# A change to a kernel

A Trainium2 kernel in raw Bass. Each change is traced through the code before it is run; then its result is given, and at the end why.

## The inputs

From the reference program:

~~~python
D_MODEL = 2048
BATCH = 1
SEQ = 256
DEPTH = 2
N_MIXERS = 2
HEAD_DIM = 64
N_HEADS = D_MODEL // HEAD_DIM
SWA_KV_HEADS = 8
SWA_GROUP = N_HEADS // SWA_KV_HEADS
WINDOW = 128
BLOCK = 128
ROPE_THETA = 500000.0
ROT_DIM = HEAD_DIM // 4
D_FF = int(math.ceil((8 * D_MODEL / 3) / 256) * 256)
N_SWA = (DEPTH + 1) // 2
N_FOX = DEPTH // 2
RMS_EPS = 1e-6
kernel_name = "hybrid_swa_sink_fox_swiglu_sandwich"
_drawn_inputs = setup_inputs
def setup_inputs(seed: int = 0) -> dict:
    key = jax.random.key(seed)
    ks = jax.random.split(key, 10)
    f32 = jnp.float32
    x = jax.random.normal(ks[0], (BATCH, SEQ, D_MODEL), f32)
    positions = jnp.broadcast_to(jnp.arange(SEQ, dtype=jnp.int32), (BATCH, SEQ)).astype(jnp.int32)
    norm_gains = 1.0 + 0.05 * jax.random.normal(ks[1], (DEPTH, 4, D_MODEL), f32)
    swa_in_dim = (N_HEADS + 2 * SWA_KV_HEADS) * HEAD_DIM
    swa_w_in = jax.random.normal(ks[2], (N_SWA, D_MODEL, swa_in_dim), f32) * D_MODEL ** -0.5
    swa_sinks = 0.5 * jax.random.normal(ks[3], (N_SWA, N_HEADS), f32)
    swa_w_out = jax.random.normal(ks[4], (N_SWA, N_HEADS * HEAD_DIM, D_MODEL), f32) * (N_HEADS * HEAD_DIM) ** -0.5
    fox_in_dim = 3 * N_HEADS * HEAD_DIM + N_HEADS
    fox_w_in = jax.random.normal(ks[5], (N_FOX, D_MODEL, fox_in_dim), f32) * D_MODEL ** -0.5
    fox_b_f = 2.0 + 0.5 * jax.random.normal(ks[6], (N_FOX, N_HEADS), f32)
    fox_w_out = jax.random.normal(ks[7], (N_FOX, N_HEADS * HEAD_DIM, D_MODEL), f32) * (N_HEADS * HEAD_DIM) ** -0.5
    ffn_w_gate_up = jax.random.normal(ks[8], (DEPTH, D_MODEL, 2 * D_FF), f32) * D_MODEL ** -0.5
    ffn_w_down = jax.random.normal(ks[9], (DEPTH, D_FF, D_MODEL), f32) * D_FF ** -0.5
    return {"x": x, "positions": positions, "norm_gains": norm_gains,
            "swa_w_in": swa_w_in, "swa_sinks": swa_sinks, "swa_w_out": swa_w_out,
            "fox_w_in": fox_w_in, "fox_b_f": fox_b_f, "fox_w_out": fox_w_out,
            "ffn_w_gate_up": ffn_w_gate_up, "ffn_w_down": ffn_w_down}
def setup_inputs(seed=0):
    import zlib
    import numpy as np
    out = dict(_drawn_inputs(seed))
    spreads = {}
    factors = {}
    for name, (base, spread) in spreads.items():
        noise = np.random.default_rng([zlib.crc32(name.encode()), seed]).standard_normal(out[name].shape)
        drawn = base * np.exp(spread * noise) if base else spread * noise
        out[name] = __import__('jax').numpy.asarray(drawn.astype(out[name].dtype))
    for name, factor in factors.items():
        out[name] = (out[name] * factor).astype(out[name].dtype)
    return out
~~~

## The kernel

This version passes the check below. Parts that the changes do not touch are left out, as marked.

~~~python
from contextlib import ExitStack
import concourse.bass as bass
import numpy as np
from concourse import mybir
from concourse.alu_op_type import AluOpType as ALU
F32 = mybir.dt.float32
F32R = mybir.dt.float32r
I32 = mybir.dt.int32
ACT = mybir.ActivationFunctionType
AX = mybir.AxisListType
P = 128
D = 2048
SEQ = 256
NT = SEQ // P
KT = D // P
CH = 512
NC_D = D // CH
DH = 64
NH = D // DH
GH = CH // DH
NG = NH // GH
KV = 8
D_FF = 5632
FG = D_FF // CH
ROT = DH // 4
HALF = ROT // 2
EPS = 1e-6
SCALE = DH ** -0.5
THETA = 500000.0
NEG = -1.0e30
LOWEST = -3.0e38
ON_PE = 1
UT = 16
STEPS = NT * UT
RING = 24
STAGE = 8
PAIR = 2
NSTAGE = STAGE // PAIR
LOOP_UNITS = 3
LT = LOOP_UNITS * UT
SWA_UNITS = 2 + NG
FOX_UNITS = 3 * NG
U_SWA = 0
U_SWA_OUT = U_SWA + SWA_UNITS
U_FFN = [U_SWA_OUT + NC_D, 0]
U_FOX = U_FFN[0] + 3 * FG
U_FOX_OUT = U_FOX + FOX_UNITS
U_FFN[1] = U_FOX_OUT + NC_D
U_END = U_FFN[1] + 3 * FG
STD = dict(scores={6: (0, 1), 22: (2, 3)},
           maxima={6: (0, 1), 8: (2, 3), 22: (4, 5), 24: (6, 7)},
           exps={7: 0, 8: 1, 10: 2, 11: 3, 23: 4, 24: 5, 26: 6, 27: 7},
           scaled={9: 0, 13: 1, 25: 2, 29: 3}, turned={},
           pv={36: (0, 1), 54: (2, 3)}, out={37: 0, 55: 1})
LAST = dict(scores={6: (0, 1), 24: (2,), 31: (3,)},
            maxima={6: (0, 1), 8: (2, 3), 24: (4, 5), 31: (6, 7)},
            exps={7: 0, 8: 1, 10: 2, 11: 3, 25: 4, 26: 5, 32: 6, 33: 7},
            scaled={10: 0, 14: 1, 28: 2, 35: 3},
            turned={15: 0, 17: 1, 19: 2, 21: 3, 31: 4, 33: 5, 38: 6, 40: 7},
            pv={26: (0, 1), 43: (2, 3)}, out={})
FOX = dict(scores={14: (0, 1), 34: (2, 3)},
           maxima={14: (0, 1), 20: (2, 3), 34: (4, 5), 40: (6, 7)},
           exps={15: 0, 16: 1, 21: 2, 22: 3, 35: 4, 36: 5, 41: 6, 42: 7},
           scaled={19: 0, 25: 1, 39: 2, 45: 3}, turned={},
           pv={49: (0,), 60: (1,), 69: (2,), 80: (3,)}, out={61: 0, 81: 1})
FOX_LAST = dict(scores={14: (0, 1), 34: (2, 3)},
                maxima={14: (0, 1), 16: (2, 3), 34: (4, 5), 36: (6, 7)},
                exps={15: 0, 16: 1, 18: 2, 19: 3, 35: 4, 36: 5, 38: 6, 39: 7},
                scaled={17: 0, 21: 1, 37: 2, 41: 3},
                turned={22: 0, 24: 1, 26: 2, 28: 3, 46: 4, 48: 5, 50: 6, 52: 7},
                pv={43: (0, 1), 60: (2, 3)}, out={})
QK_ATTENDED = 22
HP = GH // 2
X0_STEPS = {1: (22, 24, 26, 28), 2: (25, 27, 29, 31), 3: (22, 24, 26, 28)}
X0_REST_STEPS = {1: (24, 26, 28, 30), 2: (27, 29, 31, 32), 3: (24, 26, 28, 30)}
Y_GAIN_STEPS = {2: (23, 28, 30), 4: (23, 27)}
X_STEPS = {1: (8, 11, 14, 18), 2: (9, 12, 14, 18), 3: (8, 11, 14, 18)}
X_REST_STEPS = {1: (10, 13, 16, 20), 2: (10, 13, 15, 19), 3: (10, 13, 16, 20)}
FG_STEPS = dict(split=34, gate=42, copy=44, turn=46, z=48, exp=50, log=52, cumulate=56, read=57)
HIDDEN_TURNED = {(1, 17): (0, 0), (1, 19): (0, 1), (2, 1): (1, 0), (2, 3): (1, 1)}
HIDDEN_HI = {(1, 25): 0, (2, 5): 1}
HIDDEN_LO = {(1, 23): 0, (2, 5): 1}
HIDDEN_LO_LAST = {(1, 23): 0, (2, 9): 1}
Q = 32
KEYS_TURNED = (1, 4, 7, 10)
QUERIES_TURNED = (18, 20)
P_STORED = {12: 0, 16: 1, 28: 2, 32: 3}
P_LOADED = {24: 0, 28: 1, 40: 2, 44: 3}
EARLY_O = {20 + 2 * kp: kp for kp in range(4)}
LATE_O = {0: [(0, 1)], 2: [(1, 1)], 4: [(2, 1)], 5: [(3, 1)], 10: [(4, 0), (4, 1)], 25: [(5, 0), (5, 1)],
          28: [(6, 0), (6, 1)], 44: [(7, 0), (7, 1)]}
LATE_O_FOX = {0: [(0, 1)], 2: [(1, 1)], 4: [(2, 1)], 5: [(3, 1)], 8: [(4, 0), (4, 1)], 10: [(5, 0), (5, 1)],
              14: [(6, 0), (6, 1)], 34: [(7, 0), (7, 1)]}
OUT_PHASES = ((0, 0, 0, 8), (0, 1, 0, 8), (1, 0, 0, 8), (1, 1, 0, 8), (0, 0, 8, 12), (0, 1, 8, 12), (1, 0, 8, 12), (1, 1, 8, 12),
              (0, 0, 12, 16), (0, 1, 12, 16), (1, 0, 12, 16), (1, 1, 12, 16))
OUT_STEPS = [(c, t, j) for c, t, first, end in OUT_PHASES for j in range(first, end)]
OUT_TILES = [(c, j) for c, t, j in OUT_STEPS if t == 0]
def step_order(s, first=False):
    if first:
        return s // 4 % 2, s // 8 * 4 + s % 4
    return s // UT, s % UT
def transposes_in_order():
    number = {}
    def use(*key):
        number[key] = len(number)
    for u in range(SWA_UNITS + 1):
        if u in (1, 3, 4, 5, 6):
            use("qk", {1: 0}.get(u, u - 1), 1)
        if u in (0, 2, 3, 4, 5):
            use("qk", u, 0)
    for c in range(NG):
        use("qk", U_FOX + 3 * c + 1, 1)
    return number
TR = transposes_in_order()
TR_LOOP = TR[("qk", U_FOX + 7, 1)] - TR[("qk", U_FOX + 4, 1)]
def build(nc, x, positions, norm_gains, swa_w_in, swa_sinks, swa_w_out,
          fox_w_in, fox_b_f, fox_w_out, ffn_w_gate_up, ffn_w_down, out):
    with ExitStack() as ctx:
        def sb(name, shape, dt=F32):
            return ctx.enter_context(nc.sbuf_tensor(name, shape, dt))
        def sem(name):
            return ctx.enter_context(nc.semaphore(name))
        ring_hi = sb("ring_hi", [P, RING, CH], F32R)
        ring_lo = sb("ring_lo", [P, RING, CH], F32R)
        stage = sb("stage", [P, STAGE, CH])
        x_sb = sb("x_sb", [P, NT, D])
        a_hi = sb("a_hi", [P, KT, SEQ], F32R)
        a_lo = sb("a_lo", [P, KT, SEQ], F32R)
        ident = sb("ident", [P, P])
        mask = sb("mask", [P, 3, P])
        g_t = sb("g_t", [P, 2 * 4 * KT])
        rope_c = sb("rope_c", [P, NT, ROT])
        rope_s = sb("rope_s", [P, NT, ROT])
        sinks = sb("sinks", [P, NH])
        sinks_p = sb("sinks_p", [P, NH])
        b_f = sb("b_f", [P, NH])
        ones = sb("ones", [P, 1])
        inv_freq = sb("inv_freq", [P, HALF])
        half_pow = sb("half_pow", [P, 1])
        pos_i = sb("pos_i", [P, NT], I32)
        pos_f = sb("pos_f", [P, NT])
        ssq = sb("ssq", [P, NT, NC_D])
        xsq = sb("xsq", [P, NT])
        post_ms = sb("post_ms", [P, NT])
        post_r = sb("post_r", [P, NT])
        pre_ms = sb("pre_ms", [P, NT])
        pre_r = sb("pre_r", [P, NT])
        carrier = sb("carrier", [P, 1])
        row_mx = sb("row_mx", [P, GH, NT])
        neg_mx = sb("neg_mx", [P, GH, NT])
        den = sb("den", [P, GH, NT])
        rden = sb("rden", [P, GH, NT])
        KB = 1024
        arena = sb("arena", [P, 51 * 1024 // 4])
        base = arena.manual_sbuf_range[0] if arena.manual_sbuf_range else nc.lookup_mloc(arena).addr
        base = (base + 127) // 4096 * 4096 + 3968 if base % 4096 > 3968 else base // 4096 * 4096 + 3968
        def at(name, offset, shape, dt=F32):
            return nc.alloc_sbuf_tensor_at(name, shape, dt, offset=base + offset)
        o_t = at("o_t", 0, [P, KT, SEQ])
        stg = at("stg", 16 * KB, [P, NT, CH])
        v_sb = at("v_sb", 20 * KB, [P, NT, CH])
        k_t = at("k_t", 24 * KB, [P, GH // 2, SEQ])
        q_t = at("q_t", 28 * KB, [P, GH // 2, SEQ])
        prob = at("prob", 32 * KB, [P, 4, 3 * P + NT])
        prob_t = at("prob_t", 38 * KB + 256, [P, 4, 3 * P])
        cum_b = at("cum_b", 44 * KB + 256, [P, 4, SEQ])
        p_f = at("p_f", 38 * KB + 256, [P, 2, P // Q, 6, Q])
        p_blocks = at("p_blocks", 12 * KB, [P, P // Q, 6 * Q])
        first_prob_t = at("first_prob_t", 44 * KB + 768, [P, 4, 3 * P])
        first_blocks = [at("first_blocks0", 13 * KB, [P, P // Q, 6 * Q]), at("first_blocks1", 10 * KB, [P, P // Q, 6 * Q])]
        y_sb = at("y_sb", 16 * KB, [P, NT, D])
        g_b = at("g_b", 32 * KB, [P, D])
        h_hi = at("h_hi", 0, [P, 4, SEQ], F32R)
        h_lo = at("h_lo", 4 * KB, [P, 4, SEQ], F32R)
        h_sb = at("h_sb", 8 * KB, [P, NT, CH])
        h_t = at("h_t", 12 * KB, [P, 4, SEQ])
        diag = at("diag", 40 * KB, [P, P])
        ssq_end = at("ssq_end", 41 * KB, [P, NC_D + 1])
        fg_raw = at("fg_raw", 0, [P, KT, NH])
        fg_hl = at("fg_hl", 2 * KB, [P, KT, 2, NH], F32R)
        fg_hi, fg_lo = fg_hl[:, :, 0], fg_hl[:, :, 1]
        tri = at("tri", 6 * KB, [P, P])
        fz = at("fz", 7 * KB, [P, 6, NT, NH])
        z_t = at("z_t", 9 * KB, [2 * NH, SEQ])
        cum_t = at("cum_t", 10 * KB, [NH, SEQ])
        rope_tmp = at("rope_tmp", 44 * KB + 256, [P, GH, ROT])
        gains_in = at("gains_in", 0, [P, P])
        trig = at("trig", 1 * KB, [P, 8, NT, HALF])
        bank = [ctx.enter_context(nc.psum_tensor(f"bank{b}", [P, CH], F32)) for b in range(8)]
        main = bank[0:4]
        o_ps, tr_ps = bank[2], bank[3]
        gate_ps = bank[4:6]
        pt_ps = bank[6]
        xt_ps = bank[6:8]
        x_ps = [bank[b] for b in (6, 7, 4, 5)]
        x_loaded = [sem(f"x_loaded{n}") for n in range(NT * NC_D)]
        gains_loaded, pos_loaded, sinks_loaded, bf_loaded, sinks_turned = (
            sem(n) for n in ("gains_loaded", "pos_loaded", "sinks_loaded", "bf_loaded", "sinks_turned"))
        consts_made, gains_tr, gains_made, trig_step, rope_made = (sem(n) for n in ("consts_made", "gains_tr", "gains_made", "trig_step", "rope_made"))
        ident_made, rope_part = sem("ident_made"), sem("rope_part")
        raw_loaded = [sem(f"raw_loaded{k}") for k in range(NSTAGE)]
        hi_ready, lo_ready, tile_used = sem("hi_ready"), sem("lo_ready"), sem("tile_used")
        proj_done, proj_read, roped = sem("proj_done"), sem("proj_read"), sem("roped")
        tr_done, tr_read, qk_turned = sem("tr_done"), sem("tr_read"), sem("qk_turned")
        scored, row_maxed, maxed, exped = sem("scored"), sem("row_maxed"), sem("maxed"), sem("exped")
        pt_done, pt_read, pv_done = sem("pt_done"), sem("pt_read"), sem("pv_done")
        sink_set, den_inverted, normed, o_read = (sem(n) for n in ("sink_set", "den_inverted", "normed", "o_read"))
        ot_hi = [sem(f"ot_hi{t}") for t in range(NT)]
        ot_lo = [sem(f"ot_lo{t}") for t in range(NT)]
        gate_done, gate_read, up_done, hidden = sem("gate_done"), sem("gate_read"), sem("up_done"), sem("hidden")
        ht_done, ht_last, ht_hi, ht_lo = sem("ht_done"), sem("ht_last"), sem("ht_hi"), sem("ht_lo")
        down_done, y_added, y_squared = sem("down_done"), sem("y_added"), sem("y_squared")
        gb_loaded, post_sum, post_mean, post_rstd = sem("gb_loaded"), sem("post_sum"), sem("post_mean"), sem("post_rstd")
        y_gained, x_new = sem("y_gained"), sem("x_new")
        x_sum = sem("x_sum")
        x_squared, pre_mean, pre_rstd = sem("x_squared"), sem("pre_mean"), sem("pre_rstd")
        xt_done, xt_hi, xt_lo = sem("xt_done"), sem("xt_hi"), sem("xt_lo")
        fg_loaded, fg_hi_made, fg_lo_made, fg_done = sem("fg_loaded"), sem("fg_hi_made"), sem("fg_lo_made"), sem("fg_done")
        zt_read, z_done, z_summed = sem("zt_read"), sem("z_done"), sem("z_summed")
        fz_dve, fz_act, tri_made, cum_done, cum_made, cum_stored = (sem(n) for n in ("fz_dve", "fz_act", "tri_made", "cum_done", "cum_made", "cum_stored"))
        cum_loaded = [sem(f"cum_loaded{k}") for k in range(4)]
        fg_scaled = sem("fg_scaled")
        biased, stored = sem("biased"), sem("stored")
        p_turned, p_stored, pv_pair = sem("p_turned"), sem("p_stored"), sem("pv_pair")
        p_loaded = [sem(f"p_loaded{k}") for k in range(2)]
        first_turned = sem("first_turned")
        first_stored, first_loaded = ([sem(f"first_{name}{k}") for k in range(2)] for name in ("stored", "loaded"))
        diag_made, pe_summed, pe_read, pe_stored = sem("diag_made"), sem("pe_summed"), sem("pe_read"), sem("pe_stored")
        cum_dram = nc.dram_tensor("cum_scratch", (NH, SEQ), F32, kind="Internal").ap()
        p_dram = [nc.dram_tensor(f"p_scratch{m}", (P, 6 * P), F32, kind="Internal").ap() for m in range(HP)]
        first_dram = [nc.dram_tensor(f"first_scratch{m}", (P, 6 * P), F32, kind="Internal").ap() for m in range(HP)]
        def weights(u, i, pr):
            def cols(w, first, row=0):
                return w[row + pr * PAIR * P:row + (pr + 1) * PAIR * P, bass.ds(first, CH)].rearrange("(k p) n -> p k n", p=P)
            n_out, kp = out_chunk(u), pr
            if n_out is not None and n_out < 2:
                n_out, j = OUT_TILES[UT * n_out + PAIR * pr]
                kp = j // PAIR
            if u < U_SWA_OUT:
                c = u - U_SWA
                return cols(swa_w_in[0], D + CH * c if c < 2 else CH * (c - 2))
            if u < U_FFN[0]:
                G, half = divmod(kp, 2)
                w = swa_w_out[0][CH * G:CH * (G + 1), bass.ds(CH * n_out, CH)]
                return [w[row:row + PAIR * DH].rearrange("(m d) n -> d m n", d=DH)
                        for row in (PAIR * DH * half, CH // 2 + PAIR * DH * half)]
            if u < U_FOX or u >= U_FFN[1]:
                layer = 0 if u < U_FOX else 1
                g, part = divmod(u - U_FFN[layer], 3)
                g = g + i
                if part < 2:
                    return cols(ffn_w_gate_up[layer], g * CH + part * D_FF)
                n, k = divmod(pr, 2)
                return ffn_w_down[layer][bass.ds(g * CH + k * PAIR * P, PAIR * P), n * CH:(n + 1) * CH].rearrange(
                    "(k p) n -> p k n", p=P)
            if u < U_FOX_OUT:
                c, part = divmod(u - U_FOX, 3)
                return cols(fox_w_in[0], c * CH + (D, 0, 2 * D)[part] + i * CH)
            return fox_w_out[0][kp * PAIR * P:(kp + 1) * PAIR * P, bass.ds(CH * n_out, CH)].rearrange("(k p) n -> p k n", p=P)
        def loads_before(pair):
            turn = pair // NSTAGE + 1
            in_halves = min(max(turn - U_SWA_OUT * UT // STAGE, 0), NC_D * UT // STAGE)
            return 16 * (turn + in_halves)
        def gain_row(u):
            if u < U_SWA_OUT:
                return 0
            if U_FOX <= u < U_FOX_OUT:
                return 4
            for layer in range(2):
                if U_FFN[layer] <= u < U_FFN[layer] + 3 * FG and (u - U_FFN[layer]) % 3 < 2:
                    return 4 * layer + 2
            return None
        def mixer_unit(u):
            return u - U_SWA if u < U_FFN[0] else SWA_UNITS + NC_D + u - U_FOX
        def wait_stg_turned(eng, u, i, t):
            if u <= U_FOX:
                if u > 0:
                    eng.wait_ge(tr_done, TR[("qk", 5 if u == U_FOX else 0 if u == 2 else u - 1, t)] + 1)
                return
            c, part = divmod(u - U_FOX, 3)
            if part == 0 and t == 1:
                eng.wait_ge(tr_done, TR[("qk", u - 2, 1)] + 1 + TR_LOOP * i)
            else:
                eng.wait_ge(qk_turned, 2 * c + part + 2 * i)
        def tok(t):
            return slice(t * P, (t + 1) * P)
        def col(n):
            return slice(n * CH, (n + 1) * CH)
        def half(h):
            first = (NC_D - 1) * CH + h * CH // 2
            return slice(first, first + CH // 2)
        def whole_program(loop, unit):
            def looped(u, n):
                with loop(n) as i:
                    for part in range(LOOP_UNITS):
                        unit(u + part, i)
            def straight(first, last):
                for u in range(first, last):
                    unit(u, 0)
# ... lines 300 to 306 left out
        def ffn_part(u):
            for layer in range(2):
                if U_FFN[layer] <= u < U_FFN[layer] + 3 * FG:
                    return (layer, *divmod(u - U_FFN[layer], 3))
            return None
        def attended(u):
            if 3 <= u <= 6:
                return u - 3
            if U_FOX <= u < U_FOX_OUT and (u - U_FOX) % 3 == 2:
                return NG + (u - U_FOX) // 3
            return None
        def groups(u, s):
            for v, at_step in ((u - 2, s + 2 * STEPS), (u - 1, s + STEPS), (u, s)):
                G = attended(v)
                if G is not None:
                    tables = (STD, LAST) if G < NG else (FOX, FOX_LAST)
                    yield G, tables[(G + 1) % NG == 0], at_step
        def score_bank(G, h):
            m, a = divmod(h, 2)
            if G == NG - 1 and m >= 2:
                return bank[(5, 7)[a]]
            return bank[((3, 5), (4, 7))[m % 2][a]]
        def out_bank(u, t):
            if u == 1:
                return main[2 + t]
            return bank[3 + t] if out_chunk(u) == 1 else main[t]
        def turn_bank(u, t):
            return bank[4] if (u, t) == (0, 1) else pt_ps
        def columns(t, sink=False):
            first = t * (P + 1)
            return slice(first, first + (t + 1) * P + sink)
        def outputs_read(G, half):
            return 2 * (G - G // NG) + half
        def head_outputs(kp, t):
            if kp // 2 == NG - 1:
                return o_ps[:, :].rearrange("p (k m) -> p k m", k=2)[:, :, tok(t)]
            return o_t[:, 2 * kp:2 * kp + 2, tok(t)]
        def head_slot(G, m, a):
            return 2 * m + a
        def turned_by_dma(G):
            return (G + 1) % NG != 0
        def p_number(G, j):
            return GH * (G // NG) + j
        def turned_columns(G):
            return first_prob_t if G < NG else prob_t
        def holds_qk(u):
            return u in (0, 2, 3, 4, 5)
        def qk_transposed(u, s):
            if u <= 1:
                return [(0, t) for t in range(NT) if (u, s) == (1, 14 + 6 * t)]
            found = []
            if u < U_FOX and holds_qk(u) and s == (24 if attended(u) is None else QK_ATTENDED):
                found.append((u, 0))
            if s == 4 and (holds_qk(u - 1) and not is_v(u) or u >= U_FOX and is_v(u)):
                found.append((u - 1, 1))
            return found
        def qk_copied(u, s):
            late = attended(u) is not None
            return [(v, t) for v, t in qk_transposed(u, s) if t or not late] + [(v, t) for v, t in qk_transposed(u, s - 1) if not t and late]
        def is_v(u):
            return u == 1 or (U_FOX <= u < U_FOX_OUT and (u - U_FOX) % 3 == 2)
        def out_chunk(u):
            if U_SWA_OUT <= u < U_FFN[0]:
                return u - U_SWA_OUT
            if U_FOX_OUT <= u < U_FFN[1]:
                return u - U_FOX_OUT
            return None
        def turned_on_pe(g, t):
            return g == FG - 1 and t == 1
        def hidden_transposed(g, t):
            if turned_on_pe(g, t):
                return xt_ps[t][:, :].rearrange("p (k m) -> p k m", k=4)
            return h_t[:, :, tok(t)]
        def wait_transposed(eng, layer, g, i, t):
            if turned_on_pe(g, t):
                eng.wait_ge(ht_last, layer + 1)
            else:
                eng.wait_ge(ht_done, 2 * (layer * FG + g) - layer + t + 1 + 2 * i)
        def wait_swept(eng, u, i, t, n=0):
            ffn = ffn_part(u)
            if t == 1 and out_chunk(u) == 0:
                eng.wait_ge(tile_used, UT * u + 28)
            elif t == 1:
                eng.wait_ge(tile_used, UT * u + (4 * (n + 1) if ffn and ffn[2] == 2 else UT) + LT * i)
            elif ffn is None:
                eng.wait_ge(proj_done, mixer_unit(u) + 1 + LOOP_UNITS * i)
            elif ffn[2] < 2:
                eng.wait_ge((gate_done, up_done)[ffn[2]], ffn[0] * FG + ffn[1] + 1 + i)
            else:
                eng.wait_ge(down_done, NC_D * (ffn[0] * FG + ffn[1]) + n + 1 + NC_D * i)
        def x_part(b, t, q):
            k = NT * q + t if b == 0 else NC_D * t + q
            return NT * NC_D * b + k, x_ps[k % NC_D]
        def y_gain_count(b, t, q):
            k = NT * q + t if b % 2 else NC_D * t + q
            return 8 * (b - 1) + k + 1
        pt_before, qk_before = {}, {}
        for u in range(U_FFN[1]):
            for s in range(STEPS):
                for G, when, at_step in groups(u, s):
                    if at_step in when["turned"]:
                        qk_before[G, when["turned"][at_step]] = len(pt_before)
                for v, t in qk_transposed(u, s):
                    pt_before[v, t] = len(qk_before)
        ENDS = {U_FFN[0] - 1: 1, U_FOX - 1: 2, U_FFN[1] - 1: 3, U_END - 1: 4}
        block = ctx.enter_context(nc.Block())
        @block.sync
        def _(sp):
            def load_x(t, q):
                sp.dma_start(x_sb[:, t, col(q)], x[0, tok(t), col(q)]).then_inc(x_loaded[2 * q + t], 16)
            def store_probabilities(G, m):
                sp.wait_ge(first_turned, HP * G + m + 1)
                if G > 0:
                    sp.wait_ge(first_loaded[m % 2], 64 * (2 * (G - 1) + m // 2 + 1))
                sp.dma_start(first_dram[m], first_blocks[m % 2][:, :, :].rearrange("p b r -> p (b r)")).then_inc(first_stored[m % 2], 16)
            def load_probabilities(G, m):
                sp.wait_ge(first_stored[m % 2], 16 * (2 * G + m // 2 + 1))
                if G > 0 or m > 1:
                    sp.wait_ge(pv_done, 2 * G + m // 2)
                blocks = first_dram[m].rearrange("(a j) (b r) -> b j a r", a=P // Q, b=P // Q)
                for b in range(P // Q):
                    sp.dma_start(p_f[Q * b:Q * (b + 1), m % 2, :, :, :].rearrange("p a n i -> p a (n i)"), blocks[b]).then_inc(first_loaded[m % 2], 16)
            def carry_probabilities(u, pr):
                v, s = (u - 1, 4 * pr - 12) if pr > 2 else (u - 2, 4 * pr + 20)
                for G in range(NG - 1):
                    at_step = STEPS * (v - 3 - G) + s
                    if at_step in P_STORED:
                        store_probabilities(G, P_STORED[at_step])
                    if at_step in P_LOADED:
                        load_probabilities(G, P_LOADED[at_step])
            def unit(u, i):
                for pr in range(UT // PAIR):
# ... lines 439 to 470 left out
        def _(act):
# ... lines 472 to 486 left out
            def x_heads(b, t, q):
                n, ps = x_part(b, t, q)
                act.wait_ge(xt_done, n + 1)
                nc.scalar.activation(a_hi[:, 4 * q:4 * q + 4, tok(t)],
                                     ps[:, :].rearrange("p (k m) -> p k m", k=4), ACT.Identity).then_inc(xt_hi, 1)
            def x_squares(b, t):
                act.wait_ge(xt_done, x_part(b, t, NC_D - 1)[0] + 1)
                nc.scalar.activation(y_sb[:, t, :], x_sb[:, t, :], ACT.Square, accum_out=xsq[:, t:t + 1]).then_inc(x_squared, 1)
            def chunk_squares(t, q):
                nc.scalar.activation(y_sb[:, t, col(q)], x_sb[:, t, col(q)], ACT.Square,
                                     accum_out=ssq[:, t, q:q + 1]).then_inc(x_squared, 1)
# ... lines 498 to 519 left out
            def exponentials(G, i, j):
                n = GH * G + j
                act.wait_ge(maxed, n + 1 + GH * i)
                sink = G < NG
                if sink:
                    act.wait_ge(sink_set, HP * G + j // 2 + 1)
                b = j % 4
                for t in range(NT):
                    cols = columns(t, sink)
                    last = nc.scalar.activation(prob[:, b, cols], prob[:, b, cols], ACT.Exp, bias=neg_mx[:, j, t:t + 1],
                                                accum_out=den[:, j, t:t + 1])
                last.then_inc(exped, 1)
            def read_probabilities(G, i, j):
                act.wait_ge(pt_done, p_number(G, j) + 1)
                nc.scalar.activation(turned_columns(G)[:, j % 4, :], pt_ps[:, 0:3 * P], ACT.Identity).then_inc(pt_read, 1)
            def read_output(G, i, g4):
                act.wait_ge(pv_done, 2 * G + g4 + 1 + 2 * i)
                first = 4 * (G % NG) + 2 * g4 + 4 * i
                nc.scalar.activation(o_t[:, bass.ds(first, 2), :], o_ps[:, :].rearrange("p (k m) -> p k m", k=2),
                                     ACT.Identity).then_inc(o_read, 1)
            def o_heads(layer, kp, t):
                G, g4 = divmod(kp, 2)
                if G == NG - 1:
                    act.wait_ge(pv_done, 2 * (NG * layer + G) + g4 + 1)
                else:
                    act.wait_ge(o_read, outputs_read(NG * layer + G, g4) + 1)
                wait_swept(act, (U_SWA_OUT, U_FOX_OUT)[layer] - 1, 0, t)
                nc.scalar.activation(a_hi[:, 2 * kp:2 * kp + 2, tok(t)], head_outputs(kp, t), ACT.Identity).then_inc(ot_hi[t], 1)
            def forget_gate(s):
                if s == FG_STEPS["split"]:
                    act.wait_ge(fg_scaled, 1)
                    nc.scalar.activation(fg_hi, fg_raw[:, :, :], ACT.Identity).then_inc(fg_hi_made, 1)
                if s == FG_STEPS["exp"]:
                    act.wait_ge(fz_dve, 2)
                    nc.scalar.activation(fz[:, 2], fz[:, 1], ACT.Exp).then_inc(fz_act, 1)
                    act.wait_ge(fz_act, 1)
                    nc.scalar.activation(fz[:, 3], fz[:, 2], ACT.Ln, bias=1.0).then_inc(fz_act, 1)
            def unit(u, i):
                ffn = ffn_part(u)
                for s in range(STEPS):
                    if s == 0 and u > 1 and ffn_part(u - 1) is None and out_chunk(u - 1) != 0:
                        read_projection(u - 1, i, 1)
                    if u == 0 and s in (4, 10):
                        read_projection(0, i, s // 10)
                    if u + 1 in (U_SWA_OUT, U_FOX_OUT) and s in EARLY_O:
                        o_heads(0 if u < U_FOX else 1, EARLY_O[s], 0)
                    if ffn is None:
                        n = out_chunk(u)
                        if n in (0, 1):
                            for kp, t in (LATE_O if u < U_FOX else LATE_O_FOX).get(STEPS * n + s, ()):
                                o_heads(0 if u < U_FOX else 1, kp, t)
                            if n == 1 and s in (20, 24):
                                read_projection(u - 1, i, (s - 20) // 4)
# ... lines 573 to 578 left out
                    for G, when, at_step in groups(u, s):
                        if at_step in when["turned"]:
                            read_probabilities(G, i, when["turned"][at_step])
                        if at_step in when["exps"]:
                            exponentials(G, i, when["exps"][at_step])
# ... lines 584 to 618 left out
            def squares_of_y(b, t, n):
                f = (b // 2) * FG - 1
                act.wait_ge(y_added, 8 * f + 4 * t + n + 1)
                to = ssq_end[:, n:n + 1] if (b, t) == (4, 1) else ssq[:, t, n:n + 1]
                nc.scalar.activation(main[n][:, :], y_sb[:, t, col(n)], ACT.Square, accum_out=to).then_inc(y_squared, 1)
# ... lines 624 to 647 left out
        def _(dve):
            def rest_tile(u, i, j):
                n = u * UT + j
                dve.wait_ge(hi_ready, n + 1 + LT * i)
                row = gain_row(u)
                src, hi, lo = stage[:, n % STAGE, :], ring_hi[:, n % RING, :].bitcast(F32), ring_lo[:, n % RING, :]
                if row is None:
                    nc.vector.tensor_tensor(lo, src, hi, ALU.subtract).then_inc(lo_ready, 1)
                else:
                    nc.vector.scalar_tensor_tensor(out=lo, in0=src, scalar=g_t[:, row * KT + j:row * KT + j + 1], in1=hi,
                                                   op0=ALU.mult, op1=ALU.subtract).then_inc(lo_ready, 1)
            def x_rests(b, t, q):
                n, ps = x_part(b, t, q)
                dve.wait_ge(xt_hi, n + 1)
                hi = a_hi[:, 4 * q:4 * q + 4, tok(t)].bitcast(F32)
                nc.vector.tensor_tensor(a_lo[:, 4 * q:4 * q + 4, tok(t)], ps[:, :].rearrange("p (k m) -> p k m", k=4),
                                        hi, ALU.subtract).then_inc(xt_lo, 1)
            def x_mean(b, t):
                if b == 0:
                    dve.wait_ge(x_squared, NT * NC_D)
                    nc.vector.tensor_reduce(xsq[:, t:t + 1], ssq[:, t, :], AX.X, ALU.add).then_inc(x_sum, 1)
                    dve.wait_ge(x_sum, t + 1)
                else:
                    dve.wait_ge(x_squared, NT * NC_D + NT * (b - 1) + t + 1)
                nc.vector.tensor_scalar(pre_ms[:, t:t + 1], xsq[:, t:t + 1], 1.0 / D, EPS, ALU.mult, ALU.add).then_inc(pre_mean, 1)
            def y_mean(b, t):
                if b % 2:
                    dve.wait_ge(proj_read, 2 * mixer_unit((U_FFN[0] if b == 1 else U_FFN[1]) - 1) + t + 1)
                else:
                    dve.wait_ge(y_squared, 8 * (b // 2 - 1) + 4 * t + (5 if (b, t) == (4, 1) else 4))
                src = ssq_end[:, :] if (b, t) == (4, 1) else ssq[:, t, :]
                nc.vector.tensor_reduce(post_ms[:, t:t + 1], src, AX.X, ALU.add).then_inc(post_sum, 1)
                dve.wait_ge(post_sum, 2 * (b - 1) + t + 1)
                nc.vector.tensor_scalar(post_ms[:, t:t + 1], post_ms[:, t:t + 1], 1.0 / D, EPS, ALU.mult, ALU.add).then_inc(post_mean, 1)
            def y_gain(b, t, q):
                dve.wait_ge(gb_loaded, 16 * b)
                if b % 2:
                    dve.wait_ge(proj_read, 2 * mixer_unit((U_FFN[0] if b == 1 else U_FFN[1]) - NC_D + q) + t + 1)
                else:
                    dve.wait_ge(y_squared, 8 * (b // 2 - 1) + 4 * t + q + (2 if (b, t, q) == (4, 1, 3) else 1))
                nc.vector.tensor_tensor(y_sb[:, t, col(q)], y_sb[:, t, col(q)], g_b[:, col(q)], ALU.mult).then_inc(y_gained, 1)
            def residual_sum(b, t, q):
                if q == 0:
                    dve.wait_ge(post_rstd, 2 * (b - 1) + t + 1)
                dve.wait_ge(y_gained, y_gain_count(b, t, q))
                nc.vector.scalar_tensor_tensor(out=x_sb[:, t, col(q)], in0=y_sb[:, t, col(q)], scalar=post_r[:, t:t + 1],
                                               in1=x_sb[:, t, col(q)], op0=ALU.mult, op1=ALU.add).then_inc(x_new, 1)
            def read_transposed(u, i, t):
                n = TR[("qk", u, t)]
                dve.wait_ge(tr_done, n + 1 + TR_LOOP * i)
                dst = k_t if u == 0 else q_t
                nc.vector.tensor_copy(dst[:, :, tok(t)], turn_bank(u, t)[:, :].rearrange("p (k m) -> p k m", k=GH // 2)).then_inc(tr_read, 1)
            def turn_keys(u, i, a):
                if a == 0:
                    dve.wait_ge(proj_read, 2 * mixer_unit(u) + 2 + 6 * i)
                for b in range(P // Q):
                    src = stg[Q * a:Q * (a + 1), :, :].rearrange("p t (k b j) -> p t k b j", k=4, j=Q)[:, :, :, b, :]
                    dst = k_t[Q * b:Q * (b + 1), :, :].rearrange("p k (t a i) -> p t k a i", t=NT, i=Q)[:, :, :, a, :]
                    last = nc.vector.transpose(dst, src)
                if a == P // Q - 1:
                    last.then_inc(qk_turned, 1)
            def turn_queries(u, i, half):
                if half == 0:
                    dve.wait_ge(proj_read, 2 * mixer_unit(u) + 1 + 6 * i)
                for a in (2 * half, 2 * half + 1):
                    for b in range(P // Q):
                        src = stg[Q * a:Q * (a + 1), 0, :].rearrange("p (k b j) -> p k b j", k=4, j=Q)[:, :, b, :]
                        last = nc.vector.transpose(q_t[Q * b:Q * (b + 1), :, Q * a:Q * (a + 1)], src)
                if half == 1:
                    last.then_inc(qk_turned, 1)
            def turn_probabilities(G, i, m):
                dve.wait_ge(normed, GH * G + 2 * m + 2 + GH * i)
                if G < NG:
                    blocks, turned = first_blocks[m % 2], first_turned
                    if 2 * G + m // 2 > 0:
                        dve.wait_ge(first_stored[m % 2], 16 * (2 * G + m // 2))
                else:
                    blocks, turned = p_blocks, p_turned
                    n = HP * (G - NG) + m
                    if n > 0:
# ... lines 728 to 731 left out
                nc.vector.transpose(blocks[:, :, 2 * Q:6 * Q].rearrange("p b (h t i) -> p h t b i", t=2, i=Q),
                                    pair[:, :, columns(1)].rearrange("p h (t b j) -> p h t b j", t=2, j=Q)).then_inc(turned, 1)
            def masked_max(G, i, j):
                n = GH * G + j
# ... lines 736 to 758 left out
            def normalise(G, i, m):
                dve.wait_ge(exped, GH * G + 2 * m + 2 + GH * i)
                pair = slice(2 * m, 2 * m + 2)
                nc.vector.reciprocal(rden[:, pair, :], den[:, pair, :]).then_inc(den_inverted, 1)
                dve.wait_ge(den_inverted, HP * G + m + 1 + HP * i)
                for a in range(2):
                    j = 2 * m + a
                    p = prob[:, j % 4, :]
                    for t in range(NT):
                        last = nc.vector.tensor_scalar(p[:, columns(t)], p[:, columns(t)], rden[:, j, t:t + 1], None, ALU.mult)
                    last.then_inc(normed, 1)
            def o_rests(layer, kp, t):
                dve.wait_ge(ot_hi[t], 8 * layer + kp + 1)
                if kp // 2 == NG - 1 and t == 0:
                    dve.wait_ge(ot_hi[1], 8 * layer + kp + 1)
                nc.vector.tensor_tensor(a_lo[:, 2 * kp:2 * kp + 2, tok(t)], head_outputs(kp, t),
                                        a_hi[:, 2 * kp:2 * kp + 2, tok(t)].bitcast(F32), ALU.subtract).then_inc(ot_lo[t], 1)
            def forget_gate(s):
                if s == FG_STEPS["split"] - 4:
# ... lines 778 to 804 left out
            def read_cumulated():
                dve.wait_ge(cum_done, 1)
                dve.wait_ge(z_done, 1)
                nc.vector.tensor_scalar(cum_t[:, :], gate_ps[0][0:NH, 0:SEQ], -1.0 / SCALE, None, ALU.mult).then_inc(cum_made, 1)
            def unit(u, i):
                ffn = ffn_part(u)
                for s in range(STEPS):
# ... lines 812 to 842 left out
                    if ffn is None:
                        for v, t in qk_copied(u, s):
                            read_transposed(v, i, t)
                        if u + 1 in (U_SWA_OUT, U_FOX_OUT) and s in EARLY_O:
                            o_rests(0 if u < U_FOX else 1, EARLY_O[s], 0)
                        if n in (0, 1):
                            for kp, t in (LATE_O if u < U_FOX else LATE_O_FOX).get(STEPS * n + s, ()):
                                o_rests(0 if u < U_FOX else 1, kp, t)
                        if U_FOX <= u < U_FOX_OUT:
                            part = (u - U_FOX) % 3
# ... lines 853 to 891 left out
            def turn_hidden(layer, g, i, t, half):
                if half == 0:
                    dve.wait_ge(hidden, 2 * (layer * FG + g) + t + 1 + 2 * i)
                for a in (2 * half, 2 * half + 1):
                    for b in range(P // Q):
                        src = h_sb[Q * a:Q * (a + 1), t, :].rearrange("p (k b j) -> p k b j", k=4, j=Q)[:, :, b, :]
                        last = nc.vector.transpose(h_t[Q * b:Q * (b + 1), :, P * t + Q * a:P * t + Q * (a + 1)], src)
                if half == 1:
                    last.then_inc(ht_done, 1)
# ... lines 901 to 1002 left out
            def rstd(src, dst, t, meaned, count, done):
                pool.wait_ge(meaned, count)
                nc.gpsimd.tensor_tensor(dst[:, t:t + 1], src[:, t:t + 1], half_pow[:, :], ALU.pow).then_inc(done, 1)
            def post(b, t):
                rstd(post_ms, post_r, t, post_mean, 2 * (b - 1) + t + 1, post_rstd)
# ... lines 1008 to 1024 left out
            def set_sinks(G, m):
                h = GH * G + 2 * m
                if h >= 4:
                    pool.wait_ge(exped, h - 2)
                b = 2 * m % 4
                nc.gpsimd.tensor_copy(prob[:, b:b + 2, P:3 * P + NT:2 * P + 1],
                                      sinks_p[:, h:h + 2].unsqueeze(2).to_broadcast([P, 2, NT])).then_inc(sink_set, 1)
            def load_cum(c, j):
                pool.dma_start(cum_b[:, j % 4, :], cum_dram[GH * c + j:GH * c + j + 1, :].to_broadcast([P, SEQ])).then_inc(
                    cum_loaded[j % 4], 16)
            def store_probabilities(c, m):
                pool.wait_ge(p_turned, HP * c + m + 1)
                pool.dma_start(p_dram[m], p_blocks[:, :, :].rearrange("p b r -> p (b r)")).then_inc(p_stored, 16)
            def load_probabilities(c, m):
                pool.wait_ge(p_stored, 16 * (HP * c + m + 1))
                if m < 2:
                    pool.wait_ge(pv_done, 2 * (NG + c))
                elif m == 2:
                    pool.wait_ge(pv_pair, 2 * c + 1)
                else:
                    pool.wait_ge(pv_done, 2 * (NG + c) + 1)
                blocks = p_dram[m].rearrange("(a j) (b r) -> b j a r", a=P // Q, b=P // Q)
                for b in range(P // Q):
                    pool.dma_start(p_f[Q * b:Q * (b + 1), m % 2, :, :, :].rearrange("p a n i -> p a (n i)"), blocks[b]).then_inc(p_loaded[m % 2], 16)
# ... lines 1049 to 1064 left out
            def load_gains(b):
                layer, which = divmod(b - 1, 2)
                pool.dma_start(g_b[:, :], norm_gains[layer, 2 * which + 1, :].partition_broadcast(P)).then_inc(gb_loaded, 16)
# ... lines 1068 to 1125 left out
        def _(pe):
            def product(dst, hi_a, lo_a, hi_w, lo_w, start, stop):
                nc.tensor.matmul(dst, hi_a, hi_w, start=start, stop=False)
                nc.tensor.matmul(dst, hi_a, lo_w, start=False, stop=False)
                return nc.tensor.matmul(dst, lo_a, hi_w, start=False, stop=stop)
            def transpose_x(b, t, q):
                n, ps = x_part(b, t, q)
                if b == 0:
                    pe.wait_ge(x_loaded[n], 16)
                else:
                    pe.wait_ge(x_new, 8 * (b - 1) + 4 * t + q + 1)
                if n >= 4:
                    pe.wait_ge(xt_lo, n - 3)
                for k in range(4):
                    last = nc.tensor.transpose(ps[:, k * P:(k + 1) * P], x_sb[:, t, col(q)][:, k * P:(k + 1) * P], ident[:, :])
                last.then_inc(xt_done, 1)
            def free_tr(n, i):
                if n >= 1:
                    pe.wait_ge(tr_read, n + TR_LOOP * i)
# ... lines 1145 to 1173 left out
            def transpose_p(G, i, j):
                n = GH * G + j
                pe.wait_ge(normed, n + 1 + GH * i)
                if p_number(G, j):
                    pe.wait_ge(pt_read, p_number(G, j))
                pe.wait_ge(tr_read, qk_before[G, j])
                for k in range(3):
                    last = nc.tensor.transpose(pt_ps[:, k * P:(k + 1) * P], prob[:, j % 4, k * P + (k > 0):][:, 0:P], ident[:, :])
                last.then_inc(pt_done, 1)
# ... lines 1183 to 1212 left out
            def qk_unit(G):
                return 2 + G if G < NG else U_FOX + 3 * (G - NG) + 1
            def hidden_transposes(f, t):
                pe.wait_ge(hidden, 2 * f + t + 1)
                for k in range(4):
                    last = nc.tensor.transpose(xt_ps[t][:, k * P:(k + 1) * P], h_sb[:, t, k * P:(k + 1) * P], ident[:, :])
                last.then_inc(ht_last, 1)
            def forget_gate():
                pe.wait_ge(fg_lo_made, 1)
                for k in range(KT):
                    if k > 0:
                        nc.tensor.matmul(gate_ps[0][0:NH, 0:SEQ], fg_hi[:, k - 1, :], a_lo[:, k - 1, :], start=False, stop=False)
                    if k == KT - 1:
                        nc.tensor.matmul(gate_ps[0][0:NH, 0:SEQ], fg_hi[:, k, :], a_lo[:, k, :], start=False, stop=False)
                    last = nc.tensor.matmul(gate_ps[0][0:2 * NH, 0:SEQ], fg_hl[:, k, :, :], a_hi[:, k, :], start=k == 0, stop=k == KT - 1)
                last.then_inc(fg_done, 1)
            def transpose_gates():
                pe.wait_ge(zt_read, 1)
                for t in range(NT):
                    last = nc.tensor.transpose(gate_ps[1][:, t * 2 * NH:(t + 1) * 2 * NH], z_t[:, tok(t)], ident[0:2 * NH, 0:2 * NH])
                last.then_inc(z_done, 1)
            def cumulate():
                pe.wait_ge(fz_dve, 3)
                pe.wait_ge(tri_made, 2)
                dst = gate_ps[0]
                nc.tensor.matmul(dst[0:NH, 0:P], fz[:, 4, 0, :], tri[:, :], start=True, stop=True)
                nc.tensor.matmul(dst[0:NH, P:SEQ], fz[:, 4, 0, :], ones[:, :].to_broadcast([P, P]), start=True, stop=False)
                nc.tensor.matmul(dst[0:NH, P:SEQ], fz[:, 4, 1, :], tri[:, :], start=False, stop=True).then_inc(cum_done, 1)
            def input_block(u, t, j):
                b = {0: 0, U_FFN[0]: 1, U_FOX: 2, U_FFN[1]: 3}.get(u)
                if b is not None and j % 4 == 0:
                    pe.wait_ge(xt_lo, x_part(b, t, j // 4)[0] + 1)
                if out_chunk(u) in (0, 1) and j % 2 == 0:
                    pe.wait_ge(ot_lo[t], 8 * (0 if u < U_FOX else 1) + j // 2 + 1)
# ... lines 1247 to 1282 left out
            def unit(u, i):
                ffn = ffn_part(u)
                down = ffn is not None and ffn[2] == 2
                for s in range(STEPS):
# ... lines 1287 to 1315 left out
                    for G, when, at_step in groups(u, s):
                        for m in when["pv"].get(at_step, ()):
                            times_v(G, i, m)
                        if at_step in when["turned"]:
                            transpose_p(G, i, when["turned"][at_step])
                    if ffn is None:
                        for v, t in qk_transposed(u, s):
# ... lines 1323 to 1340 left out
            def keep_busy(n):
                for _ in range(n):
                    nc.tensor.matmul(o_ps[:, 0:P], ident[:, :], ident[:, :], start=True, stop=True)
# ... lines 1344 to 1354 left out
INPUTS = ["x", "positions", "norm_gains", "swa_w_in", "swa_sinks", "swa_w_out", "fox_w_in", "fox_b_f", "fox_w_out",
          "ffn_w_gate_up", "ffn_w_down"]
def kernel(**inputs):
    import concourse.bacc as bacc
    from concourse.bass_utils import run_bass_kernel_spmd
    nc = bacc.Bacc("TRN2", target_bir_lowering=False, num_devices=1, dynamic_dma_scratch_size=8192)
    arrays = {name: np.ascontiguousarray(inputs[name]) for name in INPUTS}
    handles = [nc.dram_tensor(name, a.shape, mybir.dt.from_np(a.dtype), kind="ExternalInput").ap() for name, a in arrays.items()]
    result = nc.dram_tensor("out", arrays["x"].shape, F32, kind="ExternalOutput").ap()
    build(nc, *handles, result)
    return run_bass_kernel_spmd(nc, [arrays], core_ids=[0]).results[0]["out"]
~~~

## The check

Each version is built for the chip and then run in the instruction-level simulator with its race detector on. The run must end, and the outputs must be finite and agree with the reference within bounds. A version can fail by a data race, a semaphore race, a deadlock, NaN or inf, wrong values, a read of memory that it has not written, or a refusal by the build. The simulator fills memory that was never written with NaN and refuses most reads of bytes that still belong to an earlier tile.

## Change 1, to the kernel above

~~~diff
--- before.py
+++ after.py
@@ -51,13 +51,13 @@
            maxima={6: (0, 1), 8: (2, 3), 22: (4, 5), 24: (6, 7)},
            exps={7: 0, 8: 1, 10: 2, 11: 3, 23: 4, 24: 5, 26: 6, 27: 7},
            scaled={9: 0, 13: 1, 25: 2, 29: 3}, turned={},
-           pv={36: (0, 1), 54: (2, 3)}, out={37: 0, 55: 1})
+           pv={42: (0, 1), 60: (2, 3)}, out={43: 0, 61: 1})
 LAST = dict(scores={6: (0, 1), 24: (2,), 31: (3,)},
             maxima={6: (0, 1), 8: (2, 3), 24: (4, 5), 31: (6, 7)},
             exps={7: 0, 8: 1, 10: 2, 11: 3, 25: 4, 26: 5, 32: 6, 33: 7},
             scaled={10: 0, 14: 1, 28: 2, 35: 3},
             turned={15: 0, 17: 1, 19: 2, 21: 3, 31: 4, 33: 5, 38: 6, 40: 7},
-            pv={26: (0, 1), 43: (2, 3)}, out={})
+            pv={33: (0, 1), 45: (2, 3)}, out={})
 FOX = dict(scores={14: (0, 1), 34: (2, 3)},
            maxima={14: (0, 1), 20: (2, 3), 34: (4, 5), 40: (6, 7)},
            exps={15: 0, 16: 1, 21: 2, 22: 3, 35: 4, 36: 5, 41: 6, 42: 7},
@@ -85,13 +85,14 @@
 KEYS_TURNED = (1, 4, 7, 10)
 QUERIES_TURNED = (18, 20)
 P_STORED = {12: 0, 16: 1, 28: 2, 32: 3}
-P_LOADED = {24: 0, 28: 1, 40: 2, 44: 3}
+P_LOADED = {20: 0, 24: 1, 40: 2, 44: 3}
 EARLY_O = {20 + 2 * kp: kp for kp in range(4)}
-LATE_O = {0: [(0, 1)], 2: [(1, 1)], 4: [(2, 1)], 5: [(3, 1)], 10: [(4, 0), (4, 1)], 25: [(5, 0), (5, 1)],
-          28: [(6, 0), (6, 1)], 44: [(7, 0), (7, 1)]}
+LATE_O = {0: [(0, 1)], 2: [(1, 1)], 4: [(2, 1)], 5: [(3, 1)], 14: [(4, 0), (4, 1)], 30: [(5, 0), (5, 1)],
+          35: [(6, 0), (6, 1)], 46: [(7, 0), (7, 1)]}
 LATE_O_FOX = {0: [(0, 1)], 2: [(1, 1)], 4: [(2, 1)], 5: [(3, 1)], 8: [(4, 0), (4, 1)], 10: [(5, 0), (5, 1)],
               14: [(6, 0), (6, 1)], 34: [(7, 0), (7, 1)]}
-OUT_PHASES = ((0, 0, 0, 8), (0, 1, 0, 8), (1, 0, 0, 8), (1, 1, 0, 8), (0, 0, 8, 12), (0, 1, 8, 12), (1, 0, 8, 12), (1, 1, 8, 12),
+OUT_PHASES = ((0, 0, 0, 8), (0, 1, 0, 8), (1, 0, 0, 8), (1, 1, 0, 8),
+              (0, 0, 8, 10), (0, 1, 8, 10), (1, 0, 8, 10), (1, 1, 8, 10), (0, 0, 10, 12), (0, 1, 10, 12), (1, 0, 10, 12), (1, 1, 10, 12),
               (0, 0, 12, 16), (0, 1, 12, 16), (1, 0, 12, 16), (1, 1, 12, 16))
 OUT_STEPS = [(c, t, j) for c, t, first, end in OUT_PHASES for j in range(first, end)]
 OUT_TILES = [(c, j) for c, t, j in OUT_STEPS if t == 0]
~~~

### Trace

1. The hunks in order.
 - `STD["pv"]` moves from 36/54 to 42/60 and `out` from 37/55 to 43/61. This touches o_ps (bank 2), p_f, o_t, pv_done and o_read.
 - `LAST["pv"]` moves from 26/43 to 33/45. This touches o_ps, first_prob_t, pt_read and pv_done. `turned` stays the same.
 - `P_LOADED` moves heads pairs 0 and 1 from 24/28 to 20/24. This touches p_f, first_stored, first_loaded and the sync queue.
 - `LATE_O` moves kp 4..7 from 10/25/28/44 to 14/30/35/46. This touches a_hi, a_lo, ot_hi and ot_lo.
 - `OUT_PHASES` splits j 8..12 into 8..10 and 10..12. This touches OUT_STEPS, OUT_TILES, weight order and tile_used counts.

2. Constants. CH // DH gives GH = 8 and NG = 4, so SWA_UNITS = 6 and U_SWA_OUT = 6. `attended` gives G = u - 3, so G0..G3 start at units 3, 4, 5, 6. G3 runs at steps 0..31 in unit 6 and 32..63 in unit 7. G2 at 32..63 lies in unit 6.

3. OUT_PHASES: do the tile counts still hold? The phases give 32 + 8*2 + 4*4 = 64 entries, the two units' steps. OUT_TILES is c0 j0-7, c1 j0-7, c0 8-9, c1 8-9, c0 10-11, c1 10-11, c0 12-15, c1 12-15, which is 32 entries. `n_out, j = OUT_TILES[UT * n_out + PAIR * pr]` takes even positions, and every run has even length, so each pair is two neighbouring j of one chunk. For pr 0 of the second unit it gives (0, 8), kp 4; pr 1 gives (1, 8); pr 2 gives (0, 10), kp 5. `wait_swept` uses `UT * u + 28` for chunk 0, t 1: the tiles finished are 8, 16, 18, 20, 22, 24, 28, so the number 28 is still the end of chunk 0. That count agrees. The PE's own use of OUT_STEPS is in left-out lines of `unit`.

4. LATE_O against the outputs it copies. G2's first half is produced at 42, unit 6 step 10, read by ACT at 43, step 11; kp 4 is copied at 14. The second half is at 60, step 28, read at step 29; kp 5 is copied at 30. G3's first half is at combined step 33 and kp 6 at 35; its second half at 45 and kp 7 at 46. `o_heads` waits on `o_read` or `pv_done`, and `o_rests` on `ot_hi[t]`. The consumers come at 32 (j 8, kp 4), 40 (j 10, kp 5), 48 (kp 6) and 50 (kp 7), each later than its copy. LATE_O_FOX copies kp 5 at 10, also earlier than 40. These orders hold.

5. P_LOADED: can the sync queue block a weight that PE needs? For m 0 the wait is `sp.wait_ge(pv_done, 2 * G + m // 2)`, that is 2G, reached by group G-1's pv at 60, which is step 28 of G's first unit. The load now stands at 20, eight steps before. `carry_probabilities` with `(u - 2, 4 * pr + 20)` issues that load at pr 0 of a unit two later, so all weights of the next unit have been requested already, and PE can reach step 28. For m 2 the load at 40 waits for pv at 42; it is issued at pr 5 of the unit after next, well ahead of PE's need. The stored data is asked for at 12 and 16, before 20 and 24, with `first_stored` waited on. No cycle shows.

6. STD pv at 42 and 60 against p_f. p_f has two slots, m % 2. Pairs 2 and 3 are loaded only after `pv_done` >= 2G + 1, so the late pv of pairs 0 and 1 is protected. Pair 0 of the next group waits for 2G + 2 as above. The reads of p_f sit in `times_v`, which is partly left out.

7. LAST pv at 33. G3 is not `turned_by_dma`, since (3 + 1) % 4 == 0, so its turned probabilities come by PE transposes and the ACT copy:
 `nc.scalar.activation(turned_columns(G)[:, j % 4, :], pt_ps[:, 0:3 * P], ACT.Identity).then_inc(pt_read, 1)`.
 For G < NG the target is `first_prob_t`, shape [P, 4, 3 * P]: four slots for eight heads. `turned` is {15: 0, 17: 1, 19: 2, 21: 3, 31: 4, 33: 5, 38: 6, 40: 7}. Heads 0..3 take slots 0..3 at steps 15..21; head 4 takes slot 0 again at step 31.
 Question: has the product of head 0 read slot 0 by then?

8. Before the change, pv (0, 1) stood at 26, so the PE instructions reading slots 0..3 preceded `transpose_p` of head 4 at 31. The Trainium skill, in its TensorE page, states that matmuls start and complete in program order, so `pt_done` = 5 implied that those reads were over. The copy needed no other wait.

9. After the change, PE's stream is: step 31 transpose of head 4, `.then_inc(pt_done, 1)` to 5; step 33 `times_v(3, i, 0)`, `times_v(3, i, 1)`, and then transpose of head 5, because the `pv` loop precedes the `turned` test. Head 4's copy waits only for `act.wait_ge(pt_done, p_number(G, j) + 1)`, which is 5. That count is reached before head 0's product is issued. Thus ACT may write slot 0 before, during or after PE reads it.

10. Does another wait order the pair? `transpose_p` of head 4 waits for `pt_read` >= 4, which says head 3's copy is complete and nothing about pv. It also waits for `normed` and `tr_read`, neither raised by pv. In the ACT stream, between the copies of head 3 and head 4 stand kp 5's `o_heads` at step 30, waiting for G2's `o_read`, and exponentials; G2's products at 28 are not G3's. So no printed ACT wait depends on G3's pv before head 4's copy. `times_v` may wait for some `pt_read`; to be correct it would need head 0's data there, and any wait only for the fourth copy leaves head 4's copy unordered, while a wait for the fifth would order the write first and give head 0 the wrong probabilities. Its lines are left out, so which count it uses is unseen.

11. The other slots. Head 5's transpose at 33 comes after both products, so slot 1 is safe, and slots 2 and 3 are reused at 38 and 40. The second pv at 45 follows the last `turned` at 40. FOX_LAST is untouched, with pv at 43 before `turned` at 46. The fault is thus confined to slot 0 in G3 of the first layer.

12. o_ps between halves: kp 6 reads bank 2 at 35 and its rest also, before pv at 45 overwrites it; the guard is in `times_v`, partly left out.

13. Weighing: the orders of the output projection, the loads and the late copies all hold. The one failure met is ACT's write of `first_prob_t` slot 0 for head 4, now issued ahead of PE's read for head 0 with nothing between them. It exists on every schedule as an unordered pair, which the race detector should report first. Wrong values would be the alternative should `times_v` wait past that copy. The forecast is a data race.

Verdict before the run: it fails with a data race (chance of passing: 4 in 100).

### Result

The version deadlocked.

~~~text
DeadlockException: Deadlock detected!
simulate(): machine quiescent with 14 timeline(s) still parked — deadlock:
  Core 0: ACT waits for an instruction of its own.
  The program has branches, so an instruction said to be still to come may never run.
  Core 0: ACT is stuck at I-2117 (EventSemaphore, just before kernel.py:548): o_read (Sem143) is 3 and must be >= 4. ACT I-2133 (Activation, kernel.py:539) would add 1, but comes 11 instructions after this wait, on the same engine; 6 more instructions would add to it.
  Core 0: DVE is stuck at I-5018 (TensorTensor, kernel.py:775): ot_hi0 (
~~~

## Trying a fix

ACT waits in `o_heads` for `o_read` >= 4 and has 3; its own `read_output` comes 11 instructions later. DVE waits on `ot_hi0` in `o_rests`; its line is cut. The 4 is kp 3: `outputs_read(1, 1) + 1`. `EARLY_O` copies kp 3 at unit 5 step 26, but `out` 61 puts G1's second read at step 29; the old 55 meant 23. The change to `STD` set this off. The copy must follow step 29 and precede j 6 at unit 6 step 6, so 30 keeps the delayed products. `LAST` has a like slip, found in steps 7 to 10: head 4 is turned at 31, before pv at 33 reads slot 0. Heads 4 and 5 move to 33 and 35, since pv precedes the transpose within a step.

~~~diff
--- before.py
+++ after.py
@@ -57,5 +57,5 @@
             exps={7: 0, 8: 1, 10: 2, 11: 3, 25: 4, 26: 5, 32: 6, 33: 7},
             scaled={10: 0, 14: 1, 28: 2, 35: 3},
-            turned={15: 0, 17: 1, 19: 2, 21: 3, 31: 4, 33: 5, 38: 6, 40: 7},
+            turned={15: 0, 17: 1, 19: 2, 21: 3, 33: 4, 35: 5, 38: 6, 40: 7},
             pv={33: (0, 1), 45: (2, 3)}, out={})
 FOX = dict(scores={14: (0, 1), 34: (2, 3)},
@@ -87,5 +87,5 @@
 P_STORED = {12: 0, 16: 1, 28: 2, 32: 3}
 P_LOADED = {20: 0, 24: 1, 40: 2, 44: 3}
-EARLY_O = {20 + 2 * kp: kp for kp in range(4)}
+EARLY_O = {20: 0, 22: 1, 24: 2, 30: 3}
 LATE_O = {0: [(0, 1)], 2: [(1, 1)], 4: [(2, 1)], 5: [(3, 1)], 14: [(4, 0), (4, 1)], 30: [(5, 0), (5, 1)],
           35: [(6, 0), (6, 1)], 46: [(7, 0), (7, 1)]}
~~~

At step 30 ACT has already read G1's second output, so kp 3 finds 4, and its rest is ready before unit 6 needs it. With heads 4 and 5 at 33 and 35, `pt_done` 5 follows the first products, so slot 0 is free. Semaphore totals and copy order stay. The remaining risk is a left-out guard tied to the old steps, in `times_v` or the loads, or sync held by `P_LOADED` 20 until step 28. A pass is likely. Chance of passing: 80 in 100.

The patched version passed the check.

The run confirms that the two table lines together pass; no run tried either hunk alone, and the patched version was not run on a chip. The order of the copies stays only within each table: on ACT, head 5's copy now comes after kp 6's, both at step 35. The patch cures the deadlock and gives head 4's copy the order it lacked. It keeps every line of the change and gives up two steps for the transposes of heads 4 and 5 and four for kp 3's early copy. By the printed PE loop, pv at 31 with `turned` unchanged would also order slot 0.

## Why change 1 failed

A wait cannot precede, on its own engine, the increment it needs; the code and the message give this rule. The Trainium skill's PSUM page calls ScalarE's queue strict FIFO, so a chip would hang too. Before the change G1's second read stood at 55 - 32 = step 23 of unit 5, ahead of kp 3's copy.

For slot 0 the rule is that a slot's overwrite has to be ordered after its last read.

The trace in hindsight. No step visited `EARLY_O`. Step 4 tested only `LATE_O` against the moved outputs and closed with "These orders hold"; the table one line above, unchanged in the diff, went unchecked. Subtracting 32 from `out` 61 and setting 29 beside kp 3's step 26 shows the deadlock before any run. Step 13's forecast of a data race did not come true, and its claim that the orders of the output projection all hold misses kp 3's early copy, which feeds that projection.

The unordered write of `first_prob_t` slot 0 in steps 7 to 10 was not run: ACT stops in unit 5, and head 4's copy comes in unit 6. By the printed lines it looks real. The patched version does not have it: with pv and head 4's transpose both at 33, it restores the earlier protection, PE program order followed by `pt_done`. The pass does not show which outcome the detector would have given.

To carry over. When a schedule table moves an event later, recompute the step of every wait on that event's semaphore, including waits in tables the diff leaves alone, and check that no wait, on one engine or through a chain of several, has to pass before the increment it needs can be reached. Where the order of two instructions on one engine is what protects a slot, check that order again too.
